# A change to a kernel

A Trainium2 kernel in Tile. Each change is traced through the code before it is run; then its result is given, and at the end why.

## The inputs

From the reference program:

~~~python
D_MODEL = 1024
BATCH = 1
SEQ = 256
DEPTH = 2
EPS = 1e-6
MIX_WIDTH = 512
N_BRANCH = 4
RET_HEADS = 4
RET_DK = MIX_WIDTH // RET_HEADS
RET_DV = MIX_WIDTH // RET_HEADS
RET_CHUNK = 128
ROPE_BASE = 10000.0
CONV_CH = MIX_WIDTH
CONV_WIDTH = 31
GMLP_CH = MIX_WIDTH
GMLP_GROUPS = 4
GMLP_GROUP_CH = GMLP_CH // GMLP_GROUPS
GMLP_CHUNK = 128
SWA_HEADS = 8
SWA_KV_HEADS = 2
SWA_GROUP = SWA_HEADS // SWA_KV_HEADS
SWA_HEAD_DIM = MIX_WIDTH // SWA_HEADS
SWA_WINDOW = 128
SWA_BLOCK = 128
REL_BUCKETS = 32
REL_MAX_DIST = 128
D_FF = ((8 * D_MODEL + 3 * 256 - 1) // (3 * 256)) * 256
RET_COLS = 4 * MIX_WIDTH
CONV_COLS = 2 * CONV_CH
GMLP_COLS = 2 * GMLP_CH
SWA_COLS = (SWA_HEADS + 2 * SWA_KV_HEADS) * SWA_HEAD_DIM
GATE_COLS = N_BRANCH * D_MODEL
IN_COLS = RET_COLS + CONV_COLS + GMLP_COLS + SWA_COLS + GATE_COLS
IN_SPLITS = [RET_COLS, RET_COLS + CONV_COLS, RET_COLS + CONV_COLS + GMLP_COLS,
             RET_COLS + CONV_COLS + GMLP_COLS + SWA_COLS]
~~~

The reference program's inputs, by name, type and shape:

~~~text
x: float32 [1, 256, 1024]
rel_bias: float32 [32, 8]
norm1_g: float32 [2, 1024]
w_in: float32 [2, 1024, 8960]
ret_gn_g: float32 [2, 512]
conv_w: float32 [2, 31, 1, 512]
conv_b: float32 [2, 512]
conv_ln_g: float32 [2, 512]
conv_ln_b: float32 [2, 512]
gmlp_ln_g: float32 [2, 512]
gmlp_ln_b: float32 [2, 512]
gmlp_ws: float32 [2, 4, 128, 128]
gmlp_bs: float32 [2, 4, 128]
swa_q_g: float32 [2, 64]
swa_k_g: float32 [2, 64]
swa_sinks: float32 [2, 8]
w_branch: float32 [2, 4, 512, 1024]
w_out: float32 [2, 1024, 1024]
norm2_g: float32 [2, 1024]
w_ffn_in: float32 [2, 1024, 5632]
w_ffn_out: float32 [2, 2816, 1024]
~~~

## The kernel

This version passes the check below. Parts that the changes do not touch are left out, as marked.

~~~python
import math
from contextlib import ExitStack
import concourse.bass as bass
import concourse.tile as tile
from concourse import mybir
from concourse._compat import with_exitstack
F32 = mybir.dt.float32
BF16 = mybir.dt.bfloat16
F32R = mybir.dt.float32r
AF = mybir.ActivationFunctionType
ALU = mybir.AluOpType
PSUM = bass.MemoryType.PSUM
DRAM = bass.MemoryType.DRAM
P = 128
D = 1024
T = 2
L = 2
W = 512
D_FF = 2816
TAPS = 31
EPS = 1e-6
NEG = -1e30
ROT_Q, ROT_K, RET_V, RET_G = 0, 512, 1024, 1536
CONV_A, CONV_G, GM_U, GM_V = 2048, 2560, 3072, 3584
SWA_Q, SWA_KV, GATES = 4096, 4608, 4864
BRANCHES = (3, 0, 2, 1)
FF_CHUNKS = (512, 512, 512, 512, 512, 256)
UNIT = 2048
LEAD = 96
REL, COPIES = 32, 16
C_QG, C_KG, C_CB, C_LG, C_LB, C_GB, C_SK, C_CW = 0, 1, 2, 6, 10, 14, 18, 26
NCOLS = C_CW + 4 * TAPS
K_COS, K_SIN, K_DEC, K_TRI = 0, 256, 512, 2048
NCONST = 2176
def unit_plan():
    plan = []
    def cols(mat, c0):
        plan.append((mat, 0, c0, 4, 512))
        plan.append((mat, 512, c0, 4, 512))
    cols("w_in", SWA_Q)
    plan.append(("w_in", 0, SWA_KV, 8, 256))
    for c0 in (CONV_A, CONV_G, ROT_Q, ROT_K, RET_V, RET_G, GM_V, GM_U):
        cols("w_in", c0)
    for b in BRANCHES:
        for n in range(2):
            cols("w_in", GATES + b * D + n * 512)
        for n in range(2):
            plan.append((f"w_branch{b}", 0, n * 512, 4, 512))
    for n in range(2):
        cols("w_out", n * 512)
    def ff_in(j):
        for base in (0, D_FF):
            if j == 0:
                cols("w_ffn_in", base)
            else:
                for c in range(0, FF_CHUNKS[j], 256):
                    plan.append(("w_ffn_in", 0, base + j * 512 + c, 8, 256))
    def ff_out(j):
        for r in range(0, FF_CHUNKS[j], 256):
            plan.append(("w_ffn_out", j * 512 + r, 0, 2, 1024))
    ff_in(0)
    for j in range(1, len(FF_CHUNKS)):
# ... lines 63 to 66 left out
PLAN = unit_plan()
NU = len(PLAN)
class Kernel:
    def __init__(self, ctx, tc, a, out):
        self.tc, self.nc, self.a, self.out = tc, tc.nc, a, out
        pool = lambda name, **k: ctx.enter_context(tc.tile_pool(name=name, **k))
# ... lines 73 to 75 left out
        self.hl = pool("hl", bufs=8)
        self.raw = pool("raw", bufs=6)
        self.wk = pool("wk", bufs=10)
        self.b8 = pool("b8", bufs=2)
        self.cp = pool("cp", bufs=1)
        self.sm = pool("sm", bufs=4)
# ... lines 82 to 86 left out
    def pin(self, dma):
        self.tc.keep_in_program_order(dma)
    def fetch(self, i):
        l, u = divmod(i, NU)
        _, _, _, kb, n = PLAN[u]
        halves = []
        for s in range(2):
            h = self.hl.tile([P, UNIT // 2], F32R, tag="h", name="wh")
            lo = self.hl.tile([P, UNIT // 2], F32R, tag="l", name="wl")
            src = self.raw.tile([P, UNIT // 2], F32, tag="raw", name="raw")
            dma = self.nc.sync.dma_start(out=src, in_=self.a["wu"][l, u, s])
            if i < PINNED:
                self.pin(dma)
            halves.append((h, lo, src))
        self.units[i] = (halves, kb, n)
        return halves
    def part(self, h, lo, src):
        nc = self.nc
        nc.scalar.copy(h, src)
        nc.vector.tensor_tensor(out=lo, in0=src, in1=h.bitcast(F32), op=ALU.subtract)
    def ahead(self, upto):
        while self.next_load < min(upto, L * NU):
            for half in self.fetch(self.next_load):
                self.part(*half)
            self.next_load += 1
    def take(self, n):
        i = self.pos
        self.pos += n
        self.ahead(self.pos + LOOK)
        return [self.units.pop(i + k) for k in range(n)]
    def mm(self, ps, act, k, unit, uk, n0, n, start, stop):
        nc = self.nc
        halves, kb, width = unit
        per = kb // 2
        h, lo, _ = halves[uk // per]
        c = (uk % per) * width + n0
        hs, ls = h[:, c : c + n], lo[:, c : c + n]
        xh, xl = act[:, 0, k, :], act[:, 1, k, :]
        nc.tensor.matmul(ps, xh, hs, start=start, stop=False)
        nc.tensor.matmul(ps, xh, ls, start=False, stop=False)
        nc.tensor.matmul(ps, xl, hs, start=False, stop=stop)
    def half(self, ps, act, half, k0, per, n, first=False, last=False):
        h, lo, _ = half
        for p, (a, w) in enumerate(((0, h), (1, h), (0, lo))):
            for i in range(per):
                self.nc.tensor.matmul(
                    ps, act[:, a, k0 + i, :], w[:, i * n : (i + 1) * n],
                    start=first and p == 0 and i == 0, stop=last and p == 2 and i == per - 1,
                )
    def cols(self, act, t, units, ps, k0=0, last=8):
        n = units[0][2]
        k = k0
        for u in units:
            for uk in range(u[1]):
                self.mm(ps[:, :n], act[t], k, u, uk, 0, n, k == 0, k == last - 1)
                k += 1
    def bank(self, pool=None, tag="mid"):
        return (pool or self.mid).tile([P, 512], F32, tag=tag, name=tag)
    def abank(self):
        return self.bank(self.acc, "acc")
    def work(self, name):
        return self.wk.tile([P, 512], F32, tag="wk", name=name)
    def small(self, name, n=10):
        return self.sm.tile([P, n], F32, tag="s" + str(n), name=name, bufs=4)
    def transpose4(self, src):
        ps = self.bank()
        for b in range(4):
            self.nc.tensor.transpose(ps[:, b * P : (b + 1) * P], src[:, b * P : (b + 1) * P], self.ident)
        return ps
    def split(self, dst, k0, src, scale):
        nc = self.nc
        h, lo = dst[:, 0, k0 : k0 + 4, :], dst[:, 1, k0 : k0 + 4, :]
        s = src.rearrange("p (k m) -> p k m", k=4)
        nc.scalar.activation(h, s, AF.Copy, scale=scale)
# ... lines 161 to 166 left out
    def rsqrt(self, out, v):
        n = v.shape[1]
        self.nc.gpsimd.tensor_tensor(out=out, in0=v, in1=self.nhalf[:, :n], op=ALU.pow)
    def y_tile(self):
        return self.yp.tile([P, T, 2, 4, P], F32R, tag="yT", name="yT")
    def mmT(self, ps, unit, uk, c0, k, start, stop):
        nc = self.nc
        halves, kb, width = unit
        per = kb // 2
        h, lo, _ = halves[uk // per]
# ... lines 177 to 184 left out
        )
    def colsT(self, unit, c0):
        ps = self.bank()
        for k in range(8):
            self.mmT(ps, unit, k, c0, k, k == 0, k == 7)
        return ps
    def fold(self, dst, i, ps):
        out = dst.rearrange("p (t b m) -> p t b m", t=T, b=2)[:, :, i, :]
        main, low = (ps[:, n : n + T * P].rearrange("p (t m) -> p t m", t=T) for n in (0, T * P))
        self.nc.scalar.copy(out, low)
        self.nc.vector.tensor_tensor(out=out, in0=main, in1=out, op=ALU.add)
    def norm_sums(self, t, dve=False):
        nc = self.nc
        x = self.x[t]
        ms = self.small("ms")
        junk = [self.work("hn") for _ in range(2)]
        for n in range(2):
            xs = x[:, n * 512 : (n + 1) * 512]
            if dve and n == 1:
                nc.vector.tensor_tensor_reduce(
                    out=junk[n], in0=xs, in1=xs, scale=1.0 / D, scalar=0.0,
                    op0=ALU.mult, op1=ALU.add, accum_out=ms[:, n : n + 1],
                )
            else:
                nc.scalar.activation(junk[n], xs, AF.Square, scale=1.0 / 32.0, accum_out=ms[:, n : n + 1])
        nc.vector.tensor_scalar(
            out=ms[:, 2:3], in0=ms[:, 0:1], scalar1=ms[:, 1:2], scalar2=EPS, op0=ALU.add, op1=ALU.add
        )
        self.rsqrt(ms[:, 3:4], ms[:, 2:3])
        return ms, junk
    def norm_scale(self, t, sums, g):
        ms, hn = sums
        for n in range(2):
            self.nc.vector.scalar_tensor_tensor(
                out=hn[n], in0=self.x[t][:, n * 512 : (n + 1) * 512], scalar=ms[:, 3:4], in1=g[n],
                op0=ALU.mult, op1=ALU.mult,
            )
        return hn
    def norm(self, t):
        hn = self.norm_scale(t, self.norm_sums(t), [self.ng[:, n * 512 : (n + 1) * 512] for n in range(2)])
        def late():
            hT = self.hT[:, t]
            for n in range(2):
                self.split(hT, 4 * n, self.transpose4(hn[n]), 1.0)
            return hT
        return late
    def load_norm(self, l, which):
        g = self.cp.tile([P, D], F32, tag="ng", name="ng")
        self.pin(self.nc.sync.dma_start(out=g, in_=self.a["norms"][l, which : which + 1, :].broadcast_to([P, D])))
        return g
    def setup(self):
        nc, cp, a = self.nc, self.cp, self.a
        self.x = [cp.tile([P, D], F32, name=f"x{t}") for t in range(T)]
        self.hT = self.ht.tile([P, T, 2, 8, P], F32R, name="hT")
        self.ident = cp.tile([P, P], F32, name="ident")
        self.nhalf = self.lead.tile([P, LEAD], F32, name="nhalf")
        self.ones = self.sm.tile([1, P], F32, tag="jk", name="ones", bufs=1)
        nc.gpsimd.memset(self.ones, 1.0)
        nc.gpsimd.memset(self.nhalf, -0.5)
        self.uT = cp.tile([P, 4, TAPS - 1 + T * P], F32, name="uT")
        nc.gpsimd.memset(self.uT[:, :, : TAPS - 1], 0.0)
    def opening(self):
        nc, a, pin = self.nc, self.a, self.pin
        self.setup()
        nc.scalar.dma_start(out=self.ident, in_=a["ident"])
        for n in range(2):
            c = slice(n * 512, (n + 1) * 512)
            pin(nc.sync.dma_start(out=self.x[0][:, c], in_=a["x"][0:P, c]))
        grow = []
        for n in range(2):
            grow.append(self.wk.tile([1, W], F32, tag="wk", name="grow"))
            nc.scalar.dma_start(out=grow[n], in_=a["norms"][0, 0:1, n * 512 : (n + 1) * 512])
        relhot = self.wk.tile([REL + 1, 8 + 384], F32, tag="wk", name="relhot")
        nc.scalar.dma_start(out=relhot, in_=a["relhot"])
        w = [h for i in range(3) for h in self.fetch(i)]
        self.next_load = self.pos = 3
        pin(nc.sync.dma_start(out=self.x[1], in_=a["x"][P : 2 * P]))
        warm = self.wk.tile([P, W], BF16, tag="wk", name="warm")
        wide = self.sm.tile([REL + 1, COPIES, 8], F32, tag="kn", name="wide", bufs=2)
        EN = mybir.EngineType
        with self.tc.manual_schedule(engines={EN.PE, EN.Activation, EN.DVE, EN.Pool}):
            nc.vector.memset(warm, 0.0)
            idle = self.bank()
            def warm_up(n, width=W):
                for _ in range(n):
                    nc.tensor.matmul(idle[:, :width], warm[:, :P], warm[:, :width], start=True, stop=True)
            def high(i, pieces=1):
                h, _, src = w[i]
                for c in range(pieces):
                    s = slice(c * 1024 // pieces, (c + 1) * 1024 // pieces)
                    nc.scalar.copy(h[:, s], src[:, s])
            def low(i, pieces=1):
                h, lo, src = w[i]
                for c in range(pieces):
                    s = slice(c * 1024 // pieces, (c + 1) * 1024 // pieces)
                    nc.vector.tensor_tensor(out=lo[:, s], in0=src[:, s], in1=h[:, s].bitcast(F32), op=ALU.subtract)
            def split_parts(dst, k0, src):
                h, lo = dst[:, 0, k0 : k0 + 4, :], dst[:, 1, k0 : k0 + 4, :]
                v = src.rearrange("p (k m) -> p k m", k=4)
                return (
                    lambda: nc.scalar.copy(h, v),
                    lambda: nc.vector.tensor_tensor(out=lo, in0=v, in1=h.bitcast(F32), op=ALU.subtract),
                )
            warm_up(7)
            gps = [self.abank() for _ in range(2)]
            for n in range(2):
                nc.tensor.matmul(gps[n], self.ones, grow[n], start=True, stop=True)
            warm_up(3)
            ms = self.norm_sums(0, True)
            nc.gpsimd.tensor_copy(
                out=wide, in_=relhot[:, 0:8].unsqueeze(1).broadcast_to([REL + 1, COPIES, 8])
            )
            hn = self.norm_scale(0, ms, gps)
            h0, h1 = (self.hT[:, t] for t in range(T))
            parts = []
            for n in range(2):
                parts.append(split_parts(h0, 4 * n, self.transpose4(hn[n])))
                warm_up(1 + 2 * n, 256)
            parts[0][0]()
            high(0, 2)
            parts[1][0]()
            for i in range(1, 6):
                high(i)
            parts[0][1]()
            low(0, 2)
            low(1)
            parts[1][1]()
            low(2)
            low(3)
            low(4)
            ms = self.norm_sums(1)
            low(5)
            warm_up(2, 256)
            z = [(self.abank(), self.abank())]
            for i in range(4):
                self.half(z[0][0], h0, w[i], 2 * i, 2, 512, i == 0, i == 3)
                if i == 0:
                    rows = self.bank()
                    nc.tensor.matmul(
                        rows[:, :384], wide.rearrange("p c h -> p (c h)"), relhot[:, 8:], start=True, stop=True
                    )
            for i in range(2):
                self.half(z[0][1][:, :256], h0, w[4 + i], 4 * i, 4, 256, i == 0, i == 1)
            hn = self.norm_scale(1, ms, gps)
            parts = []
            for n in range(2):
                parts.append(split_parts(h1, 4 * n, self.transpose4(hn[n])))
                warm_up(1 + n)
            for hi, lo in parts:
                hi()
                lo()
            r = self.work("r8")
            nc.scalar.copy(r[:, :384], rows[:, :384])
            z.append((self.abank(), self.abank()))
            for i in range(4):
                self.half(z[1][0], h1, w[i], 2 * i, 2, 512, i == 0, i == 3)
            for i in range(2):
                self.half(z[1][1][:, :256], h1, w[4 + i], 4 * i, 4, 256, i == 0, i == 1)
        self.ahead(5)
        self.rd = self.dr.tile([P, 384], F32, name="rd")
        pin(nc.sync.dma_start(out=self.rd, in_=r[:, :384]))
        return h0, h1, z
    def bias_table(self):
        self.bias = self.cp.tile([P, 8, 256], F32, name="bias")
        for i in range(P // COPIES):
            skew = bass.AP(
                self.rd.tensor, self.rd.offset + 127 - COPIES * i, ap=[[8 * 384 - 1, COPIES], [384, 8], [1, 256]]
            )
            self.pin(self.nc.sync.dma_start(out=self.bias[COPIES * i : COPIES * (i + 1)], in_=skew))
    def constants(self):
        self.const = self.cp.tile([P, NCONST], F32, name="const")
        self.pin(self.nc.sync.dma_start(out=self.const, in_=self.a["const"]))
    def layer_constants(self, l):
        nc, cp, a = self.nc, self.cp, self.a
        self.col = cp.tile([P, NCOLS], F32, tag="col", name="col")
        self.pin(nc.sync.dma_start(out=self.col, in_=a["cols"][l]))
        self.derived = cp.tile([P, 5], F32, tag="derived", name="derived")
        qk = self.derived[:, 0:1]
        nc.gpsimd.tensor_scalar(
            out=qk, in0=self.col[:, C_QG : C_QG + 1], scalar1=0.125, scalar2=None, op0=ALU.mult
        )
        nc.gpsimd.tensor_tensor(out=qk, in0=qk, in1=self.col[:, C_KG : C_KG + 1], op=ALU.mult)
        nc.gpsimd.tensor_scalar(
            out=self.derived[:, 1:5], in0=self.col[:, C_CB : C_CB + 4], scalar1=2.0, scalar2=None, op0=ALU.mult
        )
    def layer_rows(self, l):
        nc, cp, a = self.nc, self.cp, self.a
        self.rows = cp.tile([P, 3, W], F32, tag="rows", name="rows")
        self.pin(nc.sync.dma_start(out=self.rows, in_=a["rows"][l : l + 1].broadcast_to([P, 3, W])))
        self.ws = cp.tile([P, 4, P], F32, tag="ws", name="ws")
        self.pin(nc.sync.dma_start(out=self.ws, in_=a["wsT"][l]))
        tri = self.const[:, K_TRI : K_TRI + P].unsqueeze(1).broadcast_to([P, 4, P])
        nc.gpsimd.tensor_tensor(out=self.ws, in0=self.ws, in1=tri, op=ALU.mult)
    def swa_qk(self, t, psq, pskv):
        nc = self.nc
        junk = self.work("swsq")
        jk = self.sm.tile([P, P], F32, tag="jk", name="jk", bufs=1)
        ms = self.small("swms")
        nc.scalar.activation(junk, psq, AF.Square, scale=0.125)
        nc.scalar.activation(jk, pskv[:, 0:P], AF.Square, scale=0.125)
        X = mybir.AxisListType.X
        nc.vector.tensor_reduce(out=ms[:, 0:8], in_=junk.rearrange("p (h d) -> p h d", d=64), axis=X, op=ALU.add)
        nc.vector.tensor_reduce(out=ms[:, 8:10], in_=jk.rearrange("p (h d) -> p h d", d=64), axis=X, op=ALU.add)
        nc.vector.tensor_scalar(out=ms, in0=ms, scalar1=EPS, scalar2=None, op0=ALU.add)
        rs = self.small("swrs")
        self.rsqrt(rs, ms)
        qn = self.work("swqn")
        kn = self.sm.tile([P, P], F32, tag="kn", name="kn", bufs=2)
        nc.vector.tensor_tensor(
            out=qn.rearrange("p (j v d) -> p v j d", j=4, v=2),
            in0=psq.rearrange("p (v j d) -> p v j d", v=2, j=4),
            in1=rs[:, 0:8].rearrange("p (v j) -> p v j", v=2).unsqueeze(3).broadcast_to([P, 2, 4, 64]),
            op=ALU.mult,
        )
        nc.vector.tensor_tensor(
            out=kn.rearrange("p (v d) -> p v d", v=2),
            in0=pskv[:, 0:P].rearrange("p (v d) -> p v d", v=2),
            in1=rs[:, 8:10].unsqueeze(2).broadcast_to([P, 2, 64]),
            op=ALU.mult,
        )
        nc.scalar.copy(self.sv[:, t, :], pskv[:, P : 2 * P])
        return qn, kn
    def swa_qkT(self, t, qn, kn):
        nc = self.nc
        pq = self.transpose4(qn)
        pk = self.bank()
        nc.tensor.transpose(pk[:, :P], kn, self.ident)
        qT = self.work("swqT")
        nc.scalar.copy(qT, pq)
        nc.vector.tensor_scalar(
            out=self.skT[:, t * P : (t + 1) * P], in0=pk[:, :P], scalar1=self.derived[:, 0:1], scalar2=None, op0=ALU.mult
        )
        self.sqT[t] = qT
    def swa_soft(self, t):
        nc = self.nc
        nk = P * (t + 1)
        b0 = 256 - nk
        sc = self.b8.tile([P, 8, nk], F32, tag="b8", name="sc")
        mx = self.small("mx", 8)
        qT = self.sqT[t]
        for j0 in (0, 2):
            banks = [self.bank() for _ in range(2)]
            for j in (j0, j0 + 1):
                for v in range(2):
                    r = slice(64 * v, 64 * v + 64)
                    nc.tensor.matmul(
                        banks[v][:, (j - j0) * nk : (j - j0 + 1) * nk],
                        qT[r, j * P : (j + 1) * P], self.skT[r, 0:nk], start=True, stop=True,
                    )
            for j in (j0, j0 + 1):
                for v in range(2):
                    h = 4 * v + j
                    nc.vector.tensor_tensor_reduce(
                        out=sc[:, h, :], in0=banks[v][:, (j - j0) * nk : (j - j0 + 1) * nk],
                        in1=self.bias[:, h, b0:256], scale=1.0, scalar=NEG,
                        op0=ALU.add, op1=ALU.max, accum_out=mx[:, h : h + 1],
                    )
        nm = self.small("nm", 8)
        sk = self.col[:, C_SK : C_SK + 8]
        nc.vector.tensor_tensor(out=mx, in0=mx, in1=sk, op=ALU.max)
        nc.vector.tensor_scalar(out=nm, in0=mx, scalar1=-1.0, scalar2=None, op0=ALU.mult)
        es = self.small("es", 8)
        nc.vector.tensor_tensor(out=es, in0=sk, in1=mx, op=ALU.subtract)
        nc.scalar.activation(es, es, AF.Exp)
        den = self.small("den", 8)
        for h in range(8):
            nc.scalar.activation(
                sc[:, h, :], sc[:, h, :], AF.Exp, bias=nm[:, h : h + 1], accum_out=den[:, h : h + 1]
            )
        nc.vector.tensor_tensor(out=den, in0=den, in1=es, op=ALU.add)
        nc.vector.reciprocal(den, den)
        for h in range(8):
            nc.scalar.activation(sc[:, h, :], sc[:, h, :], AF.Copy, scale=den[:, h : h + 1])
        return sc
    def swa_pT(self, t, sc):
        nc = self.nc
        pT = self.b8.tile([P, t + 1, 8, P], F32, tag="b8", name="pT")
        for kb in range(t + 1):
            for h0 in (0, 4):
                ps = self.bank()
                for h in range(h0, h0 + 4):
                    nc.tensor.transpose(
                        ps[:, (h - h0) * P : (h - h0 + 1) * P], sc[:, h, kb * P : (kb + 1) * P], self.ident
                    )
                nc.scalar.copy(pT[:, kb, h0 : h0 + 4, :], ps.rearrange("p (h m) -> p h m", h=4))
        return pT
    def swa_pv(self, t, pT):
        po = self.bank()
        for kb in range(t + 1):
            for v in range(2):
                r = slice(v * 64, (v + 1) * 64)
                self.nc.tensor.matmul(
                    po[r, :], self.sv[:, kb, r], pT[:, kb, 4 * v : 4 * v + 4, :], start=(kb == 0), stop=(kb == t)
                )
        return po
    def conv_gate(self, psa, psg):
        nc = self.nc
        th = self.work("cvth")
        nc.scalar.activation(th, psg, AF.Tanh, scale=0.5)
        u = self.work("cvu")
        nc.vector.scalar_tensor_tensor(out=u, in0=th, scalar=1.0, in1=psa, op0=ALU.add, op1=ALU.mult)
        return u
    def conv_uT(self, t, u):
        ps = self.transpose4(u)
        o = TAPS - 1 + t * P
        self.nc.scalar.copy(self.uT[:, :, o : o + P], ps.rearrange("p (c m) -> p c m", c=4))
    def conv_taps(self, k0, k1):
        nc = self.nc
        w = self.col[:, C_CW : C_CW + 4 * TAPS].rearrange("p (c k) -> p c k", c=4)
        if k0 == 0:
            self.ca = self.cp.tile([P, 4, T * P], F32, tag="ca", name="ca")
# ... lines 496 to 500 left out
        for k in range(k0, min(k1, TAPS - 1)):
            for c in range(4):
# ... lines 503 to 505 left out
                )
    def layer_stats(self, src, eps, groups=1):
        nc = self.nc
        st = self.small("bst", 6 * groups)
# ... lines 510 to 518 left out
        return mvv, rs[:, groups:]
    def normed(self, dst, src, mvv, rs, groups):
        nc = self.nc
        nb = self.small("nb", groups)
# ... lines 523 to 531 left out
    def conv_norm(self, t):
        nc = self.nc
        ps = self.bank()
        for c in range(4):
            nc.tensor.transpose(ps[:, c * P : (c + 1) * P], self.ca[:, c, t * P : (t + 1) * P], self.ident)
        return (ps, *self.layer_stats(ps, 4.0 * EPS), 1)
    def conv_scale(self, *stats):
        cn = self.work("cvn")
        self.normed(cn, *stats)
        return cn
# ... lines 542 to 551 left out
        nc.scalar.activation(th, z, AF.Tanh, scale=0.5)
        nc.vector.scalar_tensor_tensor(out=z, in0=th, scalar=1.0, in1=z, op0=ALU.add, op1=ALU.mult)
        self.emit_y(1, t, z, 0.5)
    def rotary(self, t, ps):
# ... lines 556 to 569 left out
        return r1
    def ret_gate(self, t, ps):
        nc = self.nc
        th = self.work("rth")
        g = self.work("rg")
        nc.scalar.activation(th, ps, AF.Tanh, scale=0.5)
        nc.vector.scalar_tensor_tensor(out=g, in0=th, scalar=1.0, in1=ps, op0=ALU.add, op1=ALU.mult)
        nc.vector.tensor_tensor(out=g, in0=g, in1=self.rows[:, 0, :], op=ALU.mult)
        self.rg[t] = g
    def ret_scores(self):
        nc = self.nc
        qT, kT = self.rqk[:, 0], self.rqk[:, 1]
        self.rs = self.b8.tile([P, 4, 384], F32, tag="b8", name="rsc")
        for h in range(4):
            ps = self.bank()
            nc.tensor.matmul(ps[:, 0:256], kT[:, h, 0:P], qT[:, h, :], start=True, stop=True)
            nc.tensor.matmul(ps[:, 256:384], kT[:, h, P : 2 * P], qT[:, h, P : 2 * P], start=True, stop=True)
            d = self.const[:, K_DEC + 384 * h : K_DEC + 384 * (h + 1)]
            nc.vector.tensor_tensor(out=self.rs[:, h, :], in0=ps[:, :384], in1=d, op=ALU.mult)
    def ret_out(self, t):
        nc = self.nc
        ps = self.bank()
# ... lines 592 to 600 left out
    def ret_norm(self, t, *stats):
        nc = self.nc
        y = self.work("ry")
        self.normed(y, *stats)
        nc.vector.tensor_tensor(out=y, in0=y, in1=self.rg[t], op=ALU.mult)
        return y
    def gelu2(self, ps, name):
        nc = self.nc
        s, z = self.work(name + "s"), self.work(name)
        nc.scalar.activation(s, ps, AF.Square, scale=math.sqrt(0.044715))
        nc.vector.scalar_tensor_tensor(out=s, in0=s, scalar=1.0, in1=ps, op0=ALU.add, op1=ALU.mult)
        nc.scalar.activation(s, s, AF.Tanh, scale=math.sqrt(2.0 / math.pi))
        nc.vector.scalar_tensor_tensor(out=z, in0=s, scalar=1.0, in1=ps, op0=ALU.add, op1=ALU.mult)
        return z
    def gm_v(self, ps):
        v = self.gelu2(ps, "gv")
        return (v, *self.layer_stats(v, 4.0 * EPS))
# ... lines 618 to 625 left out
    def gm_out(self, t, u):
        nc = self.nc
        ps = self.bank()
# ... lines 629 to 631 left out
        for g in range(4):
# ... lines 633 to 636 left out
            )
    def chunk(self, act, pool=None):
        units = self.take(2)
        ps = [self.abank() for _ in range(T)]
        for i, u in enumerate(units):
            for t in range(T):
                self.cols(act, t, [u], ps[t], 4 * i)
            self.tick()
        return ps
    def spawn(self, gen):
        if next(gen, DONE) is not DONE:
            self.tasks.append(gen)
        return gen
    def tick(self):
        self.tasks = [g for g in self.tasks if next(g, DONE) is not DONE]
    def finish(self, gen):
        for _ in gen:
            pass
    def swa_task(self, t, psq, pskv):
        qk = self.swa_qk(t, psq, pskv)
        yield
        yield
        self.swa_qkT(t, *qk)
        yield
        yield
        sc = self.swa_soft(t)
        yield
        yield
        pT = self.swa_pT(t, sc)
        yield
        self.emit_y(3, t, self.swa_pv(t, pT), 1.0)
    def emit_y(self, b, t, src, scale):
        if b not in self.yt:
            self.yt[b] = self.y_tile()
        self.Y[b, t] = self.yt[b][:, t]
        self.split(self.Y[b, t], 0, src, scale)
    def conv_task(self, pa, pg):
        us = [self.conv_gate(pa[t], pg[t]) for t in range(T)]
        yield
        for t in range(T):
            self.conv_uT(t, us[t])
        yield
        k = 0
        per = TAP_PLAN
        for n in per:
            self.conv_taps(k, k + n)
            k += n
            yield
        st = [self.conv_norm(t) for t in range(T)]
        yield
        cn = [self.conv_scale(*st[t]) for t in range(T)]
        yield
        for t in range(T):
            self.conv_act(t, cn[t])
    def rot_task(self, ps, i):
        rs = [self.rotary(t, ps[t]) for t in range(T)]
        yield
        for t in range(T):
            pt = self.transpose4(rs[t])
            self.nc.scalar.copy(self.rqk[:, i, :, t * P : (t + 1) * P], pt.rearrange("p (h m) -> p h m", h=4))
    def ret_task(self, pg):
        for t in range(T):
            self.ret_gate(t, pg[t])
        yield
        self.ret_scores()
        yield
        st = [self.ret_out(t) for t in range(T)]
        yield
        ys = [self.ret_norm(t, *st[t]) for t in range(T)]
        yield
        yield
        for t in range(T):
            self.emit_y(0, t, self.transpose4(ys[t]), 0.5)
    def gv_task(self, pv):
        st = [self.gm_v(pv[t]) for t in range(T)]
        yield
        for t in range(T):
            self.gm_norm(t, *st[t])
    def gm_task(self, pu):
        us = [self.gelu2(pu[t], "gu") for t in range(T)]
        yield
        for t in range(T):
            self.gm_out(t, us[t])
        yield
        for t in range(T):
            self.emit_y(2, t, self.transpose4(us[t]), 0.5)
    def columns(self, l, h0, h1_late, ready=None):
        nc = self.nc
        self.Y, self.yt, tasks = {}, {}, {}
        self.sv = self.cp.tile([P, T, P], F32, tag="sv", name="sv")
        self.skT = self.cp.tile([P, T * P], F32, tag="skT", name="skT")
        self.sqT = {}
        hT = [h0, h1_late]
        if not ready:
            uq, ukv = self.take(2), self.take(1)
        for t in range(T):
            if ready:
                psq, pskv = ready[t]
            else:
                psq, pskv = self.abank(), self.abank()
                self.cols(hT, t, uq, psq)
                if t == 0:
                    hT[1] = h1_late()
                self.cols(hT, t, ukv, pskv)
            tasks[3, t] = self.spawn(self.swa_task(t, psq, pskv))
            if ready and t == 0:
                self.layer_constants(0)
        if ready:
            self.bias_table()
        pa = self.chunk(hT)
        if ready:
            self.constants()
        pg = self.chunk(hT)
        if ready:
            self.layer_rows(0)
        tasks[1] = self.spawn(self.conv_task(pa, pg))
        pq = self.chunk(hT)
        self.rqk = self.b8.tile([P, 2, 4, T * P], F32, tag="b8", name="rqk")
        tq = self.spawn(self.rot_task(pq, 0))
        pk = self.chunk(hT)
        tk = self.spawn(self.rot_task(pk, 1))
        pv = self.chunk(hT)
        self.rv, self.rg, self.gv = {}, {}, {}
        for t in range(T):
            self.rv[t] = self.work("rv")
            nc.scalar.copy(self.rv[t], pv[t])
        pg = self.chunk(hT)
        tasks[0] = self.spawn(self.ret_task(pg))
        pv = self.chunk(hT)
        tv = self.spawn(self.gv_task(pv))
        pu = self.chunk(hT)
        tasks[2] = self.spawn(self.gm_task(pu))
        need = {3: [tasks[3, 0], tasks[3, 1]], 0: [tasks[0]], 2: [tasks[2]], 1: [tasks[1]]}
        return hT, need
    def gates(self, hT):
        th = {}
        for n in range(2):
            ps = self.chunk(hT)
            for t in range(T):
                th[t, n] = self.work("gth")
                self.nc.scalar.activation(th[t, n], ps[t], AF.Tanh, scale=0.5)
        return th
    def branch_evac(self, i, t, n, ps, th):
        nc = self.nc
        m = self.mix[:, t, n * 512 : (n + 1) * 512]
        if i == 0:
            nc.vector.scalar_tensor_tensor(out=m, in0=th, scalar=1.0, in1=ps, op0=ALU.add, op1=ALU.mult)
        else:
            nc.vector.scalar_tensor_tensor(out=th, in0=th, scalar=1.0, in1=ps, op0=ALU.add, op1=ALU.mult)
            nc.vector.tensor_tensor(out=m, in0=m, in1=th, op=ALU.add)
    def branch(self, i, b, th):
# ... lines 788 to 799 left out
    def mixT(self, t):
        m = self.hT[:, t]
        for n in range(2):
            self.split(m, 4 * n, self.transpose4(self.mix[:, t, n * 512 : (n + 1) * 512]), 0.5)
        self.mT[t] = m
    def residual(self, t, n, ps):
        xs = self.x[t][:, n * 512 : (n + 1) * 512]
        self.nc.vector.tensor_tensor(out=xs, in0=xs, in1=ps, op=ALU.add)
    def project(self):
        units = [self.take(2) for _ in range(2)]
        late = []
        for t in range(T):
            for n in range(2):
                ps = self.abank()
                self.cols(self.mT, t, units[n], ps)
                if t == 0 and n == 0:
                    self.mixT(1)
                self.residual(t, n, ps)
                if t == 1 and n == 0:
                    h0 = late[0]()
            late.append(self.norm(t))
        return h0, late[1]
    def ffn(self, l, h0, h1_late):
        nc = self.nc
        accs, acts = {}, {}
        last = len(FF_CHUNKS) - 1
        hT = [h0, None]
        def gate(j, pg):
            n = FF_CHUNKS[j]
            th = self.work("fth")
# ... lines 830 to 834 left out
        def up(j, th, pu):
            n = FF_CHUNKS[j]
            nc.vector.tensor_tensor(out=th[:, :n], in0=th[:, :n], in1=pu[:, :n], op=ALU.mult)
        def to_act(j, s):
            y = self.y_tile()
            for t in range(T):
                self.split(y[:, t], 0, self.transpose4(s[t]), 0.5)
            acts[j] = [y[:, t] for t in range(T)]
        def gateT(u):
            g, th = self.work("fg"), self.work("fth")
            for i in range(2):
                self.fold(g, i, self.colsT(u, i * P))
            nc.scalar.activation(th, g, AF.Tanh, scale=0.5)
            nc.vector.scalar_tensor_tensor(out=th, in0=th, scalar=1.0, in1=g, op0=ALU.add, op1=ALU.mult)
            return th
# ... lines 850 to 906 left out
        def close(t, ns=(0, 1)):
            for n in ns:
                self.residual(t, n, accs[t, n])
                if l == L - 1:
# ... lines 911 to 913 left out
                    )
            if l + 1 < L and 1 in ns:
                late.append(self.norm(t))
        close(0)
        out_mm(last - 1, ua, (1,))
        h0 = late[0]() if late else None
        for n in range(2):
            out_mm(last, ub, (1,), (n,))
            close(1, (n,))
        return h0, late[1] if late else None
    def run(self):
        self.tasks = []
        self.mT = {}
        h0, h1, ready = self.opening()
        for i in range(3):
            self.units.pop(i)
        for l in range(L):
            hT, need = self.columns(l, h0, h1, ready if l == 0 else None)
            self.ng = self.load_norm(l, 1)
            for i, b in enumerate(BRANCHES):
                th = self.gates(hT)
                for g in need[b]:
                    self.finish(g)
                if i == 0:
                    self.mix = self.b8.tile([P, T, D], F32, tag="b8", name="mix")
                self.branch(i, b, th)
            h0, h1 = self.project()
            h0, h1 = self.ffn(l, h0, h1)
DONE = object()
TAP_PLAN = (1,) * 8 + (0, 1) * 4 + (1,) * 4 + (2,) * 7
LOOK = 2
PINNED = 10
@with_exitstack
def hybrid_trunk(ctx: ExitStack, tc: tile.TileContext, a, out):
    Kernel(ctx, tc, a, out).run()
def shape_constants():
    import numpy as np
    pos = np.arange(T * P, dtype=np.float32)
    inv = (10000.0 ** (-np.arange(64) / 64.0)).astype(np.float32)
    ang = (pos[:, None] * inv[None, :]).astype(np.float64)
    cos, sin = np.cos(ang), np.sin(ang)
    cos2 = np.concatenate([cos, cos], 1).reshape(T, P, P).transpose(1, 0, 2).reshape(P, -1)
    sin2 = np.concatenate([-sin, sin], 1).reshape(T, P, P).transpose(1, 0, 2).reshape(P, -1)
    idx = np.arange(P)
    dec = np.zeros((P, 4, 384))
    for h in range(4):
        gamma = 1.0 - 2.0 ** (-5.0 - h)
        d0 = np.arange(256)[None, :] - idx[:, None]
        full = np.where(d0 >= 0, gamma ** np.maximum(d0, 0), 0.0)
        dec[:, h, :256] = full
# ... lines 964 to 966 left out
    const = np.concatenate([cos2, sin2, dec.reshape(P, -1), tri], 1).astype(np.float32)
# ... lines 968 to 975 left out
    return const, hot, np.eye(P, dtype=np.float32)
def kernel(**inputs):
# ... lines 978 to 983 left out
    for l in range(L):
# ... lines 985 to 987 left out
        mats["w_branch3"] = mats["w_branch3"].reshape(2, 4, 64, D).transpose(1, 0, 2, 3).reshape(W, D)
        for u, (m, r0, c0, kb, n) in enumerate(PLAN):
            blk = mats[m][r0 : r0 + kb * P, c0 : c0 + n]
            wu[l, u] = blk.reshape(2, kb // 2, P, n).transpose(0, 2, 1, 3).reshape(2, P, UNIT // 2)
    cols = np.empty((L, P, NCOLS), f32)
    cols[:, :, C_QG] = np.concatenate([i["swa_q_g"]] * 2, 1)
    cols[:, :, C_KG] = np.concatenate([i["swa_k_g"]] * 2, 1)
    for c, name in ((C_CB, "conv_b"), (C_LG, "conv_ln_g"), (C_LB, "conv_ln_b")):
        cols[:, :, c : c + 4] = i[name].reshape(L, 4, P).transpose(0, 2, 1)
    cols[:, :, C_GB : C_GB + 4] = i["gmlp_bs"].transpose(0, 2, 1)
    cols[:, :, C_SK : C_SK + 8] = i["swa_sinks"][:, None, :]
    cw = i["conv_w"].reshape(L, TAPS, 4, P).transpose(0, 3, 2, 1)
    cols[:, :, C_CW:] = cw.reshape(L, P, 4 * TAPS)
    const, hot, ident = shape_constants()
    arrays = {
        "x": np.ascontiguousarray(i["x"].reshape(T * P, D)),
        "wu": wu,
        "cols": cols,
        "norms": np.ascontiguousarray(np.stack([i["norm1_g"], i["norm2_g"]], 1)),
        "rows": np.ascontiguousarray(np.stack([i["ret_gn_g"], i["gmlp_ln_g"], i["gmlp_ln_b"]], 1)),
        "wsT": np.ascontiguousarray(i["gmlp_ws"].transpose(0, 3, 1, 2)),
        "relhot": np.concatenate([np.concatenate([i["rel_bias"], np.ones((1, 8), f32)], 0), hot], 1),
        "const": const, "ident": ident,
    }
    nc = bacc.Bacc("TRN2", target_bir_lowering=False, num_devices=1)
    aps = {
        k: nc.dram_tensor(k, v.shape, mybir.dt.from_np(v.dtype), kind="ExternalInput").ap() for k, v in arrays.items()
    }
    out = nc.dram_tensor("out", (T * P, D), F32, kind="ExternalOutput").ap()
    with tile.TileContext(nc) as tc:
        hybrid_trunk(tc, aps, out)
    r = run_bass_kernel_spmd(nc, [arrays], core_ids=[0])
    return r.results[0]["out"].reshape(1, T * P, D)
~~~

## The check

Each version is built for the chip and then run in the instruction-level simulator with its race detector on. The run must end, and the outputs must be finite and agree with the reference within bounds. A version can fail by a data race, a semaphore race, a deadlock, NaN or inf, wrong values, a read of memory that it has not written, or a refusal by the build. The simulator fills memory that was never written with NaN and refuses most reads of bytes that still belong to an earlier tile. Tile gives a tile its slot at its first write; tiles of one tag take their slots in the order in which the code first writes them, while other ready work may be reordered; a deadlock over slots is found when the kernel is built.

## Change 1, to the kernel above

~~~diff
--- before.py
+++ after.py
@@ -39,7 +39,7 @@
         plan.append((mat, 512, c0, 4, 512))
     cols("w_in", SWA_Q)
     plan.append(("w_in", 0, SWA_KV, 8, 256))
-    for c0 in (CONV_A, CONV_G, ROT_Q, ROT_K, RET_V, RET_G, GM_V, GM_U):
+    for c0 in (CONV_A, CONV_G, RET_V, RET_G, ROT_Q, ROT_K, GM_V, GM_U):
         cols("w_in", c0)
     for b in BRANCHES:
         for n in range(2):
@@ -109,10 +109,10 @@
             for half in self.fetch(self.next_load):
                 self.part(*half)
             self.next_load += 1
-    def take(self, n):
+    def take(self, n, look=2):
         i = self.pos
         self.pos += n
-        self.ahead(self.pos + LOOK)
+        self.ahead(self.pos + look)
         return [self.units.pop(i + k) for k in range(n)]
     def mm(self, ps, act, k, unit, uk, n0, n, start, stop):
         nc = self.nc
@@ -236,85 +236,90 @@
         nc, cp, a = self.nc, self.cp, self.a
         self.x = [cp.tile([P, D], F32, name=f"x{t}") for t in range(T)]
         self.hT = self.ht.tile([P, T, 2, 8, P], F32R, name="hT")
-        self.ident = cp.tile([P, P], F32, name="ident")
+        self.first = cp.tile([P, P + 8], F32, name="first")
+        self.ident = self.first[:, :P]
         self.nhalf = self.lead.tile([P, LEAD], F32, name="nhalf")
-        self.ones = self.sm.tile([1, P], F32, tag="jk", name="ones", bufs=1)
-        nc.gpsimd.memset(self.ones, 1.0)
         nc.gpsimd.memset(self.nhalf, -0.5)
         self.uT = cp.tile([P, 4, TAPS - 1 + T * P], F32, name="uT")
         nc.gpsimd.memset(self.uT[:, :, : TAPS - 1], 0.0)
     def opening(self):
         nc, a, pin = self.nc, self.a, self.pin
         self.setup()
-        nc.scalar.dma_start(out=self.ident, in_=a["ident"])
+        nc.scalar.dma_start(out=self.first, in_=a["first"])
         for n in range(2):
             c = slice(n * 512, (n + 1) * 512)
             pin(nc.sync.dma_start(out=self.x[0][:, c], in_=a["x"][0:P, c]))
-        grow = []
-        for n in range(2):
-            grow.append(self.wk.tile([1, W], F32, tag="wk", name="grow"))
-            nc.scalar.dma_start(out=grow[n], in_=a["norms"][0, 0:1, n * 512 : (n + 1) * 512])
         relhot = self.wk.tile([REL + 1, 8 + 384], F32, tag="wk", name="relhot")
         nc.scalar.dma_start(out=relhot, in_=a["relhot"])
         w = [h for i in range(3) for h in self.fetch(i)]
         self.next_load = self.pos = 3
         pin(nc.sync.dma_start(out=self.x[1], in_=a["x"][P : 2 * P]))
-        warm = self.wk.tile([P, W], BF16, tag="wk", name="warm")
+        warm = self.wk.tile([P, 2 * W], BF16, tag="wk", name="warm")
         wide = self.sm.tile([REL + 1, COPIES, 8], F32, tag="kn", name="wide", bufs=2)
-        EN = mybir.EngineType
-        with self.tc.manual_schedule(engines={EN.PE, EN.Activation, EN.DVE, EN.Pool}):
-            nc.vector.memset(warm, 0.0)
+        with self.tc.manual_schedule(engines=ORDERED):
+            nc.vector.memset(warm[:, :W], 0.0)
             idle = self.bank()
-            def warm_up(n, width=W):
+            def warm_up(n, width=W, c=0):
                 for _ in range(n):
-                    nc.tensor.matmul(idle[:, :width], warm[:, :P], warm[:, :width], start=True, stop=True)
-            def high(i, pieces=1):
+                    nc.tensor.matmul(idle[:, :width], warm[:, c : c + P], warm[:, :width], start=True, stop=True)
+            def pieces(n):
+                return [slice(c * 1024 // n, (c + 1) * 1024 // n) for c in range(n)]
+            def high(i, n=1):
                 h, _, src = w[i]
-                for c in range(pieces):
-                    s = slice(c * 1024 // pieces, (c + 1) * 1024 // pieces)
+                for s in pieces(n):
                     nc.scalar.copy(h[:, s], src[:, s])
-            def low(i, pieces=1):
+            def low(i, n=1):
                 h, lo, src = w[i]
-                for c in range(pieces):
-                    s = slice(c * 1024 // pieces, (c + 1) * 1024 // pieces)
+                for s in pieces(n):
                     nc.vector.tensor_tensor(out=lo[:, s], in0=src[:, s], in1=h[:, s].bitcast(F32), op=ALU.subtract)
-            def split_parts(dst, k0, src):
-                h, lo = dst[:, 0, k0 : k0 + 4, :], dst[:, 1, k0 : k0 + 4, :]
-                v = src.rearrange("p (k m) -> p k m", k=4)
+            def scaled(t, ms, hn, n):
+                xs = self.x[t][:, n * 512 : (n + 1) * 512]
+                if n == 0:
+                    nc.scalar.activation(hn[n], xs, AF.Copy, scale=ms[:, 3:4])
+                else:
+                    nc.vector.tensor_scalar(out=hn[n], in0=xs, scalar1=ms[:, 3:4], scalar2=None, op0=ALU.mult)
+            def gained(t, hn, n):
+                ps = self.transpose4(hn[n])
+                dst = self.hT[:, t]
+                gT = self.work("gT")
+                v = gT.rearrange("p (k m) -> p k m", k=4)
+                g = self.first[:, P + 4 * n : P + 4 * n + 4].unsqueeze(2).broadcast_to([P, 4, P])
+                h, lo = (dst[:, i, 4 * n : 4 * n + 4, :] for i in range(2))
                 return (
+                    lambda: nc.vector.tensor_tensor(
+                        out=v, in0=ps.rearrange("p (k m) -> p k m", k=4), in1=g, op=ALU.mult
+                    ),
                     lambda: nc.scalar.copy(h, v),
                     lambda: nc.vector.tensor_tensor(out=lo, in0=v, in1=h.bitcast(F32), op=ALU.subtract),
                 )
-            warm_up(7)
-            gps = [self.abank() for _ in range(2)]
-            for n in range(2):
-                nc.tensor.matmul(gps[n], self.ones, grow[n], start=True, stop=True)
-            warm_up(3)
-            ms = self.norm_sums(0, True)
+            warm_up(11)
+            ms, hn = self.norm_sums(0, True)
+            nc.vector.memset(warm[:, W : W + P], 0.0)
+            warm_up(3, c=W)
             nc.gpsimd.tensor_copy(
                 out=wide, in_=relhot[:, 0:8].unsqueeze(1).broadcast_to([REL + 1, COPIES, 8])
             )
-            hn = self.norm_scale(0, ms, gps)
+            for n in range(2):
+                scaled(0, ms, hn, n)
             h0, h1 = (self.hT[:, t] for t in range(T))
-            parts = []
-            for n in range(2):
-                parts.append(split_parts(h0, 4 * n, self.transpose4(hn[n])))
-                warm_up(1 + 2 * n, 256)
-            parts[0][0]()
-            high(0, 2)
-            parts[1][0]()
-            for i in range(1, 6):
+            a0, a1 = (gained(0, hn, n) for n in range(2))
+            warm_up(4)
+            high(0)
+            for f in (a0[0], a1[0], a0[1]):
+                f()
+            high(1)
+            a1[1]()
+            for i in range(2, 6):
                 high(i)
-            parts[0][1]()
-            low(0, 2)
+            a0[2]()
+            low(0)
             low(1)
-            parts[1][1]()
+            a1[2]()
             low(2)
             low(3)
             low(4)
-            ms = self.norm_sums(1)
+            ms, hn = self.norm_sums(1)
             low(5)
-            warm_up(2, 256)
             z = [(self.abank(), self.abank())]
             for i in range(4):
                 self.half(z[0][0], h0, w[i], 2 * i, 2, 512, i == 0, i == 3)
@@ -325,22 +330,20 @@
                     )
             for i in range(2):
                 self.half(z[0][1][:, :256], h0, w[4 + i], 4 * i, 4, 256, i == 0, i == 1)
-            hn = self.norm_scale(1, ms, gps)
-            parts = []
             for n in range(2):
-                parts.append(split_parts(h1, 4 * n, self.transpose4(hn[n])))
-                warm_up(1 + n)
-            for hi, lo in parts:
-                hi()
-                lo()
+                scaled(1, ms, hn, n)
+            b0, b1 = (gained(1, hn, n) for n in range(2))
+            warm_up(3)
+            for f in (b0[0], b0[1], b1[0], b1[1], b0[2], b1[2]):
+                f()
             r = self.work("r8")
             nc.scalar.copy(r[:, :384], rows[:, :384])
+            self.ahead(4)
             z.append((self.abank(), self.abank()))
             for i in range(4):
                 self.half(z[1][0], h1, w[i], 2 * i, 2, 512, i == 0, i == 3)
             for i in range(2):
                 self.half(z[1][1][:, :256], h1, w[4 + i], 4 * i, 4, 256, i == 0, i == 1)
-        self.ahead(5)
         self.rd = self.dr.tile([P, 384], F32, name="rd")
         pin(nc.sync.dma_start(out=self.rd, in_=r[:, :384]))
         return h0, h1, z
@@ -415,30 +418,29 @@
             out=self.skT[:, t * P : (t + 1) * P], in0=pk[:, :P], scalar1=self.derived[:, 0:1], scalar2=None, op0=ALU.mult
         )
         self.sqT[t] = qT
-    def swa_soft(self, t):
+    def swa_scores(self, t, sc, mx, j0):
         nc = self.nc
         nk = P * (t + 1)
         b0 = 256 - nk
-        sc = self.b8.tile([P, 8, nk], F32, tag="b8", name="sc")
-        mx = self.small("mx", 8)
         qT = self.sqT[t]
-        for j0 in (0, 2):
-            banks = [self.bank() for _ in range(2)]
-            for j in (j0, j0 + 1):
-                for v in range(2):
-                    r = slice(64 * v, 64 * v + 64)
-                    nc.tensor.matmul(
-                        banks[v][:, (j - j0) * nk : (j - j0 + 1) * nk],
-                        qT[r, j * P : (j + 1) * P], self.skT[r, 0:nk], start=True, stop=True,
-                    )
-            for j in (j0, j0 + 1):
-                for v in range(2):
-                    h = 4 * v + j
-                    nc.vector.tensor_tensor_reduce(
-                        out=sc[:, h, :], in0=banks[v][:, (j - j0) * nk : (j - j0 + 1) * nk],
-                        in1=self.bias[:, h, b0:256], scale=1.0, scalar=NEG,
-                        op0=ALU.add, op1=ALU.max, accum_out=mx[:, h : h + 1],
-                    )
+        banks = [self.bank() for _ in range(2)]
+        for j in (j0, j0 + 1):
+            for v in range(2):
+                r = slice(64 * v, 64 * v + 64)
+                nc.tensor.matmul(
+                    banks[v][:, (j - j0) * nk : (j - j0 + 1) * nk],
+                    qT[r, j * P : (j + 1) * P], self.skT[r, 0:nk], start=True, stop=True,
+                )
+        for j in (j0, j0 + 1):
+            for v in range(2):
+                h = 4 * v + j
+                nc.vector.tensor_tensor_reduce(
+                    out=sc[:, h, :], in0=banks[v][:, (j - j0) * nk : (j - j0 + 1) * nk],
+                    in1=self.bias[:, h, b0:256], scale=1.0, scalar=NEG,
+                    op0=ALU.add, op1=ALU.max, accum_out=mx[:, h : h + 1],
+                )
+    def swa_soft(self, sc, mx):
+        nc = self.nc
         nm = self.small("nm", 8)
         sk = self.col[:, C_SK : C_SK + 8]
         nc.vector.tensor_tensor(out=mx, in0=mx, in1=sk, op=ALU.max)
@@ -655,14 +657,23 @@
     def swa_task(self, t, psq, pskv):
         qk = self.swa_qk(t, psq, pskv)
         yield
-        yield
+        for _ in range(t):
+            yield
         self.swa_qkT(t, *qk)
         yield
         yield
-        sc = self.swa_soft(t)
+        sc = self.b8.tile([P, 8, P * (t + 1)], F32, tag="b8", name="sc")
+        mx = self.small("mx", 8)
+        for j0 in (0, 2):
+            self.swa_scores(t, sc, mx, j0)
+            if j0 == 0 and t == 1:
+                yield
+        self.swa_soft(sc, mx)
+        yield
         yield
         yield
         pT = self.swa_pT(t, sc)
+        yield
         yield
         self.emit_y(3, t, self.swa_pv(t, pT), 1.0)
     def emit_y(self, b, t, src, scale):
@@ -694,9 +705,8 @@
         for t in range(T):
             pt = self.transpose4(rs[t])
             self.nc.scalar.copy(self.rqk[:, i, :, t * P : (t + 1) * P], pt.rearrange("p (h m) -> p h m", h=4))
-    def ret_task(self, pg):
-        for t in range(T):
-            self.ret_gate(t, pg[t])
+    def ret_task(self):
+        yield
         yield
         self.ret_scores()
         yield
@@ -728,7 +738,7 @@
         self.sqT = {}
         hT = [h0, h1_late]
         if not ready:
-            uq, ukv = self.take(2), self.take(1)
+            uq, ukv = self.take(2), self.take(1, 1)
         for t in range(T):
             if ready:
                 psq, pskv = ready[t]
@@ -741,6 +751,7 @@
             tasks[3, t] = self.spawn(self.swa_task(t, psq, pskv))
             if ready and t == 0:
                 self.layer_constants(0)
+        self.ahead(self.pos + 2)
         if ready:
             self.bias_table()
         pa = self.chunk(hT)
@@ -750,18 +761,20 @@
         if ready:
             self.layer_rows(0)
         tasks[1] = self.spawn(self.conv_task(pa, pg))
-        pq = self.chunk(hT)
-        self.rqk = self.b8.tile([P, 2, 4, T * P], F32, tag="b8", name="rqk")
-        tq = self.spawn(self.rot_task(pq, 0))
-        pk = self.chunk(hT)
-        tk = self.spawn(self.rot_task(pk, 1))
         pv = self.chunk(hT)
         self.rv, self.rg, self.gv = {}, {}, {}
         for t in range(T):
             self.rv[t] = self.work("rv")
             nc.scalar.copy(self.rv[t], pv[t])
         pg = self.chunk(hT)
-        tasks[0] = self.spawn(self.ret_task(pg))
+        for t in range(T):
+            self.ret_gate(t, pg[t])
+        pq = self.chunk(hT)
+        self.rqk = self.b8.tile([P, 2, 4, T * P], F32, tag="b8", name="rqk")
+        self.spawn(self.rot_task(pq, 0))
+        pk = self.chunk(hT)
+        self.spawn(self.rot_task(pk, 1))
+        tasks[0] = self.spawn(self.ret_task())
         pv = self.chunk(hT)
         tv = self.spawn(self.gv_task(pv))
         pu = self.chunk(hT)
@@ -928,7 +941,8 @@
         for i in range(3):
             self.units.pop(i)
         for l in range(L):
-            hT, need = self.columns(l, h0, h1, ready if l == 0 else None)
+            with self.tc.manual_schedule(engines=ORDERED):
+                hT, need = self.columns(l, h0, h1, ready if l == 0 else None)
             self.ng = self.load_norm(l, 1)
             for i, b in enumerate(BRANCHES):
                 th = self.gates(hT)
@@ -940,8 +954,10 @@
             h0, h1 = self.project()
             h0, h1 = self.ffn(l, h0, h1)
 DONE = object()
+ORDERED = {
+    mybir.EngineType.PE, mybir.EngineType.Activation, mybir.EngineType.DVE, mybir.EngineType.Pool
+}
 TAP_PLAN = (1,) * 8 + (0, 1) * 4 + (1,) * 4 + (2,) * 7
-LOOK = 2
 PINNED = 10
 @with_exitstack
 def hybrid_trunk(ctx: ExitStack, tc: tile.TileContext, a, out):
@@ -1007,7 +1023,8 @@
         "rows": np.ascontiguousarray(np.stack([i["ret_gn_g"], i["gmlp_ln_g"], i["gmlp_ln_b"]], 1)),
         "wsT": np.ascontiguousarray(i["gmlp_ws"].transpose(0, 3, 1, 2)),
         "relhot": np.concatenate([np.concatenate([i["rel_bias"], np.ones((1, 8), f32)], 0), hot], 1),
-        "const": const, "ident": ident,
+        "const": const,
+        "first": np.concatenate([ident, i["norm1_g"][0].reshape(8, P).T], 1),
     }
     nc = bacc.Bacc("TRN2", target_bir_lowering=False, num_devices=1)
     aps = {
~~~

### Trace

1. The diff in order.
 - `unit_plan`: RET_V and RET_G move ahead of ROT_Q and ROT_K.
 - `take`: gains `look=2`; `LOOK` goes.
 - `setup`: `first` [P, 136] replaces `ident`; `ones` (tag "jk") goes.
 - `opening`: `grow` and `gps` go; `warm` widens to [P, 1024] BF16; `scaled` and `gained` (wk tile `gT`) arrive; `ahead(5)` after the ordered block becomes `ahead(4)` inside it.
 - `swa_soft` is divided; `sc` and `mx` move to `swa_task`, whose yields change.
 - `ret_task` loses its gates; `columns` is reordered, gets `take(1, 1)` and `ahead(self.pos + 2)`, and runs under `manual_schedule`.
 - Host: `ident` becomes `first`.

2. Does the plan still match its consumers? After SWA the plan gives CONV_A, CONV_G, RET_V, RET_G, ROT_Q, ROT_K, GM_V, GM_U. `columns` now takes pa, pg, pv into `rv`, pg into `ret_gate`, pq, pk, pv into `gv_task`, pu. The host fills `wu` from the same `PLAN`. The two agree.

3. Is the gain applied to the right feature? After `transpose4(hn[n])`, block k, partition p holds feature n*512 + k*128 + p. `first` column P + 4n + k comes from `reshape(8, P).T`, so it holds g[(4n+k)*128 + p]. For n=1, k=3 that is column 135, the last. The multiply by `ms[:, 3:4]` precedes the transpose and the gain follows it; the product is the same. `gained` reads one PSUM input and one SBUF input on VectorE and writes SBUF, which the Trainium skill's PSUM page allows (at most one PSUM tensor input).

4. Is every byte of `warm` that is read also written? `warm_up(11)` reads columns 0:512, set by `memset(warm[:, :W], 0.0)`. `warm_up(3, c=W)` reads 512:640 as weights, set by `memset(warm[:, W : W + P], 0.0)`, and 0:512 as data. Nothing reads 640:1024. The tile is 2048 bytes per partition, equal to a [P, 512] F32 wk slot.

5. `norm_sums` returns `ms, junk`, so `ms, hn = ...` names the two square outputs; `scaled` overwrites hn[0] on ScalarE and hn[1] on VectorE before the transposes. Removing `gps` removes its matmuls and their acc banks; z takes four acc tiles. The mid banks peak at idle, rows, b0, b1, as many as the old block held (idle, rows and two transposes).

6. Wk tiles in the opening: relhot, warm, hn×2, gT×2, hn'×2 are 8, then gT'×2 makes at most 10 of `bufs=10`; the first hn and gT have been read by then. `r` comes after the b lambdas are written, when the first six but relhot and warm are free. `gT` first writes run a0, a1, b0, b1, in creation order.

7. Can ordered engines starve on weight slots? Tag "h" has 8 halves, four units. The opening holds units 0-2, and `ahead(4)` adds unit 3: exactly 8. Its raw slots (6) are those of unit 0, read by `high(0)`, `high(1)`, `low(0)`, `low(1)`, all earlier. `ahead(5)` in `columns` (pos=3) places unit 4 where unit 0 was; its readers, both z passes, are earlier on PE. The first `chunk`: pos=5, units 5 and 6 take the slots of units 1 and 2, also finished.

8. Layer 1: `take(2)` gives pos=NU+2 and loads to NU+4; `take(1, 1)` gives pos=NU+3 and again loads to NU+4, so four units live. A look of 2 there would have needed a fifth before the SWA matmuls, a cycle under fixed order; the argument 1 avoids it. After the loop NU+4 is loaded, when uq and ukv are consumed. Each later chunk holds 2 + 2.

9. Does tag "b8", two slots, cycle? Ticks number two per chunk. swa0: qkT at 1, sc and soft at 3, pT at 6, emit at 8. swa1: extra yield at 1, qkT at 2, first scores at 4, second and soft at 5, pT at 8, emit at 10. At tick 6 sc0 and sc1 hold both slots, and pT0's first `nc.scalar.copy` needs sc0 free, though heads 4-7 of sc0 are transposed later in the code.

10. Those later transposes run on PE and write a second mid bank; they do not need the copy. Order is kept per engine, so PE finishes sc0, the slot frees, and ScalarE copies. `swa_scores` itself uses two mid banks, so two exist. At tick 8 swa0 precedes swa1 in `self.tasks`, so `swa_pv(0)` releases pT0 before pT1's first write. `rqk` is first written at 11, when sc1 is free (tick 8); `rsc` at 14, when pT1 is free (tick 10). No cycle follows.

11. Are `rqk` halves complete before `ret_scores`? rot0 spawns after 10 and copies at 11; rot1 spawns after 12 and copies at 13. `ret_task` spawns after rot1, yields twice, and scores at 14. Complete.

12. Wk in `columns`: rv×2 live from tick 6 to 15, rg×2 from 8 to 16. With the rotary results that is 6 plus the temporaries of `rotary`, whose lines are left out. At 15: rg×2, the gelu pair and its product, still under 10. At 17: ry×2, gv×2, gu×2. The `gth` tiles follow tick 18, when ry and gu have been emitted.

13. Small tags: mx, nm, es, den are four of "s8"; soft0 ends at tick 3, so mx1 at tick 4 finds a slot. `kn` (2 slots): `wide` is read in the opening. Acc: pa and pg make four, read by `conv_gate` at spawn; `ret_gate` reads pg before pq needs banks.

14. Pinned DMAs: unit 3, rd, col, unit 4, bias. Each waits only on earlier work: rd on `r`, unit 4 on raw slots read by the opening. Bias is read from tick 3. `first` grows SBUF by 32 bytes; the total cannot be formed from the printed lines.

15. Weighing: no fault was found. The riskiest new access is pT0's first write while both b8 slots are held; the second batch of `nc.tensor.transpose(...)`, independent on PE, closes it. Residual risk is slot deadlock through the unseen bodies under fixed order. The forecast is a pass.

Verdict before the run: it passes the check (chance of passing: 77 in 100).

### Result

The version passed the check. It also gave the right result on a Trainium2 chip.

## Why change 1 passed

A near version deadlocked:

~~~text
DeadlockException: Deadlock detected!
Tile wh_4414 (needed by I-4422, InstTensorCopy from kernel.py::105) is waiting for a slot of tag 'h' of pool 'hl' (bufs=8); all of that tag's slots are held by wh_4254, wh_4258, wh_4266, wh_4270, wh_4390, wh_4394, wh_4402, wh_4406.
Tile raw_4666 (needed by I-4667, InstDMACopy from kernel.py::97) is waiting for a slot of tag 'raw' (without tag= or offset=, a tile's tag is its name) of pool 'raw' (bufs=6); all of that tag's slots are held by raw_4416, raw_4420, raw_4572, raw_4576, raw_4584, raw_4588.
If the tiles on a line above must be live at the same time, raise bufs= for their tag or give some of them another tag.
[cut]
~~~

From that version to this one:

~~~diff
--- before.py
+++ after.py
@@ -110,8 +110,8 @@
                 self.part(*half)
             self.next_load += 1
-    def take(self, n):
+    def take(self, n, look=2):
         i = self.pos
         self.pos += n
-        self.ahead(self.pos + LOOK)
+        self.ahead(self.pos + look)
         return [self.units.pop(i + k) for k in range(n)]
     def mm(self, ps, act, k, unit, uk, n0, n, start, stop):
@@ -339,4 +339,5 @@
             r = self.work("r8")
             nc.scalar.copy(r[:, :384], rows[:, :384])
+            self.ahead(4)
             z.append((self.abank(), self.abank()))
             for i in range(4):
@@ -344,5 +345,4 @@
             for i in range(2):
                 self.half(z[1][1][:, :256], h1, w[4 + i], 4 * i, 4, 256, i == 0, i == 1)
-        self.ahead(5)
         self.rd = self.dr.tile([P, 384], F32, name="rd")
         pin(nc.sync.dma_start(out=self.rd, in_=r[:, :384]))
@@ -739,5 +739,5 @@
         hT = [h0, h1_late]
         if not ready:
-            uq, ukv = self.take(2), self.take(1)
+            uq, ukv = self.take(2), self.take(1, 1)
         for t in range(T):
             if ready:
@@ -752,4 +752,5 @@
             if ready and t == 0:
                 self.layer_constants(0)
+        self.ahead(self.pos + 2)
         if ready:
             self.bias_table()
@@ -958,5 +959,4 @@
 }
 TAP_PLAN = (1,) * 8 + (0, 1) * 4 + (1,) * 4 + (2,) * 7
-LOOK = 2
 PINNED = 10
 @with_exitstack
~~~

The easiest place to break is the weight look-ahead at the start of layer 1's `columns`, now under `manual_schedule`. Tag "h" has `bufs=8`, two halves per unit, so four units fit.

In the near version `take(1)` used a look of 2. With two units (likely NU and NU+1) preloaded by the feed-forward, `take(2)` filled units NU+2 and NU+3, and `take(1)` called `ahead(NU+5)`, asking for a fifth unit before any SWA matmul had been emitted. `wh_4414` fits its first half; the eight holders named are the four earlier units. Its writer is `nc.scalar.copy(h, src)`. Unit NU's slot frees only after both t passes on PE, and the t=1 pass needs `h1_late()`, whose `split` runs `nc.scalar.activation` later on ScalarE. Fixed ScalarE order makes that a cycle (the chain is read from code; the message names only the slot waits). The raw line likely follows from it.

This version's `self.take(1, 1)` stops at `ahead(NU+4)`, and `self.ahead(self.pos + 2)` loads the fifth unit after the SWA loop. In the original, `columns` was not under `manual_schedule`, so ScalarE could take the split first.

The deciding rule, four units in eight slots with program order fixed per engine, comes from the code and the message.

The trace in hindsight. The forecast was right. Step 8 decided it: it names the fifth unit and the cycle of the near version, though not the link through `h1_late()` on ScalarE that closes it.

Step 6 is loose: "when the first six but relhot and warm are free"; relhot's last reader is the `rows` matmul and warm's is `warm_up(3)`, both coded before `r`, so all six are done.

Step 12: "At 15: rg×2, the gelu pair and its product"; `gelu2` makes only s and z, and runs at spawn after tick 14 for both t, with rv still live: rv×2, rg×2, s×2, z×2 is 8 of 10.

Step 15 calls pT0's first write with both b8 slots held a new access. The old `swa_task` also wrote pT0 at tick 6, with sc0 and sc1 both held since tick 4; only the fixed order is new there.

Steps 12 and 13 rested on unseen bodies (`rotary`, `gm_norm`, acc pool size). The result settles those slot doubts and the SBUF total left open in step 14.

To carry over. When a block with prefetching is put under fixed per-engine order, count the look-ahead tiles live before their first readers are emitted against the tag's slots, and check whether the engine that fills them also feeds those readers.
